# A change to a kernel

A Trainium2 kernel in Tile. Each change is traced through the code before it is run; then its result is given, and at the end why.

## The inputs

From the reference program:

~~~python
D_MODEL = 1024
BATCH = 1
SEQ = 512
DEPTH = 2
N_A_LAYERS = DEPTH // 2
N_B_LAYERS = DEPTH - N_A_LAYERS
SSM_GROUP = 16
SSM_GROUPS = D_MODEL // SSM_GROUP
SSM_STATE = 64
SSM_CHUNK = 128
DT_MIN = 1e-3
DT_MAX = 1e-1
HEAD_DIM = 64
N_HEADS = D_MODEL // HEAD_DIM
N_KV_HEADS = N_HEADS // 4
GQA_GROUP = N_HEADS // N_KV_HEADS
WINDOW = 128
ATTN_BLOCK = 128
ROPE_THETA = 500000.0
ROT_DIM = HEAD_DIM // 4
D_FF = 4 * D_MODEL
PLE_DIM = 256
RMS_EPS = 1e-6
NEG_INF = -1e30
CHUNK = 64
N_B_LAYERS_2 = DEPTH // 2
N_A_LAYERS_2 = DEPTH - N_B_LAYERS_2
SSM_EXPAND = 2
SSM_D_INNER = SSM_EXPAND * D_MODEL
SSM_HEAD_DIM = 64
SSM_HEADS = SSM_D_INNER // SSM_HEAD_DIM
SSM_GROUPS_2 = 8
SSM_HEADS_PER_GROUP = SSM_HEADS // SSM_GROUPS_2
SSM_STATE_2 = 128
SSM_CONV = 4
SSM_CONV_DIM = SSM_D_INNER + 2 * SSM_GROUPS_2 * SSM_STATE_2
SSM_IN_DIM = 2 * SSM_D_INNER + 2 * SSM_GROUPS_2 * SSM_STATE_2 + SSM_HEADS
SSD_CHUNK = CHUNK
DIFF_HEAD_DIM = 64
DIFF_V_DIM = 2 * DIFF_HEAD_DIM
def setup_inputs(seed=0):
    out = dict(first_inputs(seed))
    for name, value in second_inputs(seed + 1).items():
        if name != "x":
            out[name + "_2"] = value
    return out
def setup_inputs(seed=0):
    import zlib
    import numpy as np
    out = dict(_drawn_inputs(seed))
    spreads = {}
    factors = {'norm_mix': 4.861,
     'ssm_lambda_re': 8.0,
     'kv_norm': 8.0,
     'attn_sinks': 7.866,
     'norm_ple': 8.0,
     'a_conv_b_2': 5.488,
     'a_d_skip_2': 2.992,
     'kv_norm_g_2': 3.851,
     'b_norm_g_2': 3.664,
     'b_lambda_2': 8.0,
     'b_sub_g_2': 5.775}
    for name, (base, spread) in spreads.items():
        noise = np.random.default_rng([zlib.crc32(name.encode()), seed]).standard_normal(out[name].shape)
        drawn = base * np.exp(spread * noise) if base else spread * noise
        out[name] = __import__('jax').numpy.asarray(drawn.astype(out[name].dtype))
    for name, factor in factors.items():
        out[name] = (out[name] * factor).astype(out[name].dtype)
    return out
~~~

## The kernel

This version passes the check below. Parts that the changes do not touch are left out, as marked.

~~~python
import math
from collections import deque
from contextlib import ExitStack
import numpy as np
import concourse.bass as bass
import concourse.tile as tile
from concourse import mybir
from concourse._compat import with_exitstack
F32 = mybir.dt.float32
F32R = mybir.dt.float32r
I32 = mybir.dt.int32
ACTF = mybir.ActivationFunctionType
# ... lines 13 to 15 left out
S, D = 512, 1024
KD = D // 128
MUL, ADD, SUB, MAX, MIN = ALU.mult, ALU.add, ALU.subtract, ALU.max, ALU.min
NEG = -1e30
def constants():
# ... lines 21 to 25 left out
    cosT = np.ones((128, S), f32)
# ... lines 27 to 54 left out
class Weights:
# ... lines 56 to 63 left out
    def add(self, w, k0, kt, c0, cols, cut=128, kg=8, gain=None, early=False):
        u = len(self.units)
        self.units.append((w[k0:k0 + 128 * kt, c0:c0 + cols].rearrange("(k p) n -> p k n", p=128), kt, cols, early))
        gain = None if gain is None else (gain, k0 // 128)
# ... lines 68 to 72 left out
    def early_step(self, b, more=True):
# ... lines 74 to 81 left out
        if more and self.n_early < len(self.early):
            chunk, h = self.early[self.n_early]
            self.n_early += 1
            u, k, kn, c, cn, _ = chunk
            n = kn // 2
            raw = self.early_pool.tile([128, 512], F32, tag="eraw", name="eraw", bufs=4)
            last(nc.sync.dma_start(out=raw.rearrange("p (k n) -> p k n", k=n),
                                   in_=self.units[u][0][:, k + h * n:k + h * n + n, c:c + cn]))
# ... lines 90 to 92 left out
        if self.under_way and (len(self.under_way) > 2 or not more):
            piece, raw = self.under_way[0]
            (u, k, kn, c, cn, gain), h = piece
            if gain is not None:
                n = kn // 2
                o = self.gcol[gain[0]] + gain[1] + k + h * n
                g = self.gains[:, o:o + n].unsqueeze(2).to_broadcast([128, n, cn])
# ... lines 100 to 102 left out
            last(nc.scalar.activation(out=hi, in_=raw, func=ACTF.Copy))
            last(nc.vector.tensor_tensor(out=raw.bitcast(F32R), in0=raw, in1=hi.bitcast(F32), op=SUB))
# ... lines 105 to 118 left out
    def split_to(self, n):
        while self.split < min(n, len(self.chunks)):
            u, k, kn, c, cn, gain = chunk = self.chunks[self.split]
            self.load_to(u + self.ahead_dma)
            if self.units[u][3]:
                hi = self.hl_pool.tile([128, kn, cn], F32R, tag="whi", name="whi")
                lo = self.hl_pool.tile([128, kn, cn], F32R, tag="wlo", name="wlo")
                for i, t in enumerate((hi, lo)):
# ... lines 127 to 131 left out
            src = self.raw[u][:, k:k + kn, c:c + cn]
            if gain is not None:
                o = self.gcol[gain[0]] + gain[1] + k
                g = self.gains[:, o:o + kn].unsqueeze(2).to_broadcast([128, kn, cn])
                self.nc.gpsimd.tensor_tensor(out=src, in0=src, in1=g, op=MUL)
            hi = self.hl_pool.tile([128, kn, cn], F32R, tag="whi", name="whi")
            lo = self.hl_pool.tile([128, kn, cn], F32R, tag="wlo", name="wlo")
            self.nc.scalar.activation(out=hi, in_=src, func=ACTF.Copy)
            self.lo_eng.tensor_tensor(out=lo, in0=src, in1=hi.bitcast(F32), op=SUB)
            self.hl[self.split] = (hi, lo)
            self.split += 1
    def borrow(self, shape):
        return self.raw_pool.tile(shape, F32, tag="raw", name="lent")
    def borrow_pair(self, shape):
        return [self.hl_pool.tile(shape, F32, tag=t, name="lent") for t in ("whi", "wlo")]
# ... lines 147 to 151 left out
class Builder:
# ... lines 153 to 156 left out
    def __init__(self, ctx, tc, ins, out, dbg):
# ... lines 158 to 160 left out
        self.V, self.A, self.G, self.T = nc.vector, nc.scalar, nc.gpsimd, nc.tensor
        self.const = ctx.enter_context(tc.tile_pool(name="const", bufs=1))
        self.psum = ctx.enter_context(tc.tile_pool(name="psum", bufs=1, space=PSUM))
# ... lines 164 to 168 left out
    def add_slots(self, n, name):
        pool = self.ctx.enter_context(self.tc.tile_pool(name=name, bufs=1))
        for i in range(n):
            self.free.append((pool, f"{name}{i}"))
    def slot(self, dtype=F32, name="slot"):
        pool, tag = self.free.popleft()
        t = pool.tile([128, S], dtype, tag=tag, name=f"{name}_{self.n_slot}")
        self.n_slot += 1
        self.tag_of[id(t)] = (t, pool, tag)
        return t
    def drop(self, *tiles):
        for t in tiles:
            _, pool, tag = self.tag_of.pop(id(t))
            self.free.append((pool, tag))
    def bank(self, name="pm", ring="m"):
        self.rings[ring].rotate(-1)
        n = self.rings[ring][-1]
        return self.psum.tile([128, S], F32, tag=f"b{n}", name=name)
    def gbank(self, name="pg"):
        return self.bank(name, "g")
    def tt(self, out, a, b, op, eng=None):
        (eng or self.V).tensor_tensor(out=out, in0=a, in1=b, op=op)
    def ptt(self, out, a, b, op):
        self.G.tensor_tensor(out=out, in0=a, in1=b, op=op)
    def stt(self, out, a, s, b, op0, op1):
        self.V.scalar_tensor_tensor(out=out, in0=a, scalar=s, in1=b, op0=op0, op1=op1)
    def ts(self, out, a, s1, op0, s2=None, op1=None, eng=None):
        eng = eng or self.V
        if s2 is None:
            eng.tensor_scalar(out=out, in0=a, scalar1=s1, scalar2=None, op0=op0)
        else:
            eng.tensor_scalar(out=out, in0=a, scalar1=s1, scalar2=s2, op0=op0, op1=op1)
    def act(self, out, in_, func, **kw):
        self.A.activation(out=out, in_=in_, func=func, **kw)
    def mm(self, out, lhsT, rhs, start=True, stop=True):
        self.T.matmul(out=out, lhsT=lhsT, rhs=rhs, start=start, stop=stop)
    def tr(self, out, in_, k=128):
        self.T.transpose(out, in_, self.ident[:k, :k])
    def cload(self, name, shape, eng=None):
        t = self.const.tile(shape, F32, name=name)
        (eng or self.nc.sync).dma_start(out=t, in_=self.ins[name])
        return t
    def pair(self, src, g=None, name="x"):
        hi, lo = self.slot(F32R, name + "h"), self.slot(F32R, name + "l")
        if g is None:
            self.act(hi, src, ACTF.Copy)
            self.tt(lo, src, hi.bitcast(F32), SUB)
        else:
            self.act(hi, src, ACTF.Identity, scale=g)
            self.stt(lo, src, g, hi.bitcast(F32), MUL, SUB)
        return hi, lo
    def three(self, ps, whi, wlo, k, xh, xl, start, stop):
        self.mm(ps, whi[:, k, :], xh, start=start, stop=False)
        self.mm(ps, whi[:, k, :], xl, start=False, stop=False)
        self.mm(ps, wlo[:, k, :], xh, start=False, stop=stop)
# ... lines 224 to 237 left out
        self.V.tensor_copy(out=bits, in_=c)
        self.stt(out, p, 1.0, bits.bitcast(F32), ADD, MUL)
    def dsincos(self, so, co, x, n, pool):
        t = lambda nm: pool.tile([128, n], F32, tag="sc" + nm, name="sc" + nm, bufs=1)
# ... lines 242 to 264 left out
    def cmul(self, o_r, o_i, ar, ai, br, bi, t1, t2, t3, t4):
        self.tt(t1, ar, br, MUL)
        self.tt(t2, ai, bi, MUL)
        self.tt(t3, ar, bi, MUL)
        self.tt(t4, ai, br, MUL)
        self.tt(o_r, t1, t2, SUB)
        self.tt(o_i, t3, t4, ADD)
    def constants(self):
        V, const = self.V, self.const
        self.ident = self.cload("c_ident", [128, 128])
        self.sel2 = self.cload("c_sel2", [2, 128], self.nc.scalar)
        self.ones = const.tile([128, 128], F32, name="ones")
        V.memset(self.ones, 1.0)
        for name, eps in (("eps6", 1e-6), ("eps5", 1e-5), ("eps11", 1e-11)):
# ... lines 279 to 281 left out
    def s5(self, extra):
        nc, ins, tc = self.nc, self.ins, self.tc
        V, A, G = self.V, self.A, self.G
        with ExitStack() as cx:
            sm = cx.enter_context(tc.tile_pool(name="s5s", bufs=1))
            s2 = cx.enter_context(tc.tile_pool(name="s5t", bufs=2))
            small = lambda nm, n=32: sm.tile([128, n], F32, name=nm)
            pr = sm.tile([96, 128], F32, name="pr")
            ld = sm.tile([96, 2], F32, name="ld")
# ... lines 291 to 295 left out
            x4 = [[self.slot(F32, "x4") for _ in range(2)] for _ in range(4)]
            for i in range(2):
                for k in range(4):
                    nc.sync.dma_start(out=x4[k][i], in_=xv[:, k, 512 * i:512 * i + 512])
            b3 = lambda t: t.rearrange("p (r h) -> p r h", h=16)
            b_r, b_i, gm2, cn0, cn1, k0, k1 = (self.slot(F32, f"tmp{i}") for i in range(7))
            nc.scalar.dma_start(out=b3(gm2[0:2, :]), in_=ins["norm_mix"][0].rearrange("(r a h) -> a r h", a=2, h=16))
            nc.scalar.dma_start(out=b3(b_r), in_=ins["ssm_b_re"][0].rearrange("(r a) n h -> (a n) r h", a=2))
            nc.scalar.dma_start(out=b3(b_i), in_=ins["ssm_b_im"][0].rearrange("(r a) n h -> (a n) r h", a=2))
            gd = [self.slot(F32, f"gd{i}") for i in range(4)]
            for i in range(2):
                nc.scalar.dma_start(out=gd[i][0:1, :], in_=ins["norm_mix"][0:1, i * 512:(i + 1) * 512])
                nc.scalar.dma_start(out=gd[2 + i][0:1, :], in_=ins["ssm_d"][:, i * 512:(i + 1) * 512])
            for b, cn in enumerate((cn0, cn1)):
                for i, nm in enumerate(("ssm_c_re", "ssm_c_im")):
                    nc.sync.dma_start(
                        out=cn.rearrange("p (j i n) -> p j i n", j=4, i=2)[:, :, i, :],
                        in_=ins[nm][0].rearrange("(j g) h n -> (g h) j n", g=8)[:, 4 * b:4 * b + 4, :],
                    )
            two = lambda nm, sh: [sm.tile(sh, F32, name=f"{nm}{i}") for i in range(2)]
            ptr, pti, tz = two("ptr", [128, 4, 128]), two("pti", [128, 4, 128]), two("tz", [128, 4, 128])
            qr, qn = two("qr", [128, 4, 2, 5, 16]), two("qn", [128, 4, 2, 5, 16])
            xx = [sm.tile([128, 4, 129], F32, name=f"xx{k}") for k in range(4)]
            for i in range(2):
                for t in (ptr, pti, qr, qn, tz):
                    G.memset(t[i], 0.0)
            for t in xx:
                G.memset(t[:, :, 0:1], 0.0)
            self.W.lo_eng = G
# ... lines 325 to 338 stand in the diff
            self.tr(ps[:, :96], pr, 96)
            par = small("par", 96)
            V.tensor_copy(out=par, in_=ps[:, :96])
            lr, li = par[:, 0:32], par[:, 32:64]
            dt, mag, sn, co = small("dt"), small("mag"), small("sn"), small("co")
            zz = small("zz", 64)
            wr = sm.tile([128, 9, 32], F32, name="wr")
            wi = sm.tile([128, 9, 32], F32, name="wi")
            self.dexp(dt, par[:, 64:96], 32, s2)
            self.tt(zz.rearrange("p (a n) -> p a n", a=2), par[:, 0:64].rearrange("p (a n) -> p a n", a=2),
                    dt.unsqueeze(1).to_broadcast([128, 2, 32]), MUL)
            self.dsincos(sn, co, zz[:, 32:64], 32, s2)
            t1, t2, t3, t4 = (sm.tile([128, 64], F32, name=f"tp{i}") for i in range(4))
            self.dexp(mag, zz[:, 0:32], 32, s2)
            ar = sm.tile([128, 4, 32], F32, name="ar")
            ai = sm.tile([128, 4, 32], F32, name="ai")
            cut = lambda n: (t1[:, :n], t2[:, :n], t3[:, :n], t4[:, :n])
            self.tt(ar[:, 0, :], mag, co, MUL)
            self.tt(ai[:, 0, :], mag, sn, MUL)
            den, nr, cr, ci = small("den"), small("nr"), small("cr"), small("ci")
            self.tt(den, lr, lr, MUL)
            self.tt(t1[:, :32], li, li, MUL)
            self.tt(den, den, t1[:, :32], ADD)
            V.reciprocal(out=den, in_=den)
            self.ts(nr, ar[:, 0, :], -1.0, ADD)
            self.tt(t1[:, :32], nr, lr, MUL)
            self.tt(t2[:, :32], ai[:, 0, :], li, MUL)
            self.tt(cr, t1[:, :32], t2[:, :32], ADD)
            self.tt(cr, cr, den, MUL)
            self.tt(t1[:, :32], ai[:, 0, :], lr, MUL)
            self.tt(t2[:, :32], nr, li, MUL)
            self.tt(ci, t1[:, :32], t2[:, :32], SUB)
            self.tt(ci, ci, den, MUL)
# ... lines 372 to 394 stand in the diff
            self.cmul(ar[:, 2:4, :], ai[:, 2:4, :], ar[:, 0:2, :], ai[:, 0:2, :], b2(ar), b2(ai), *map(v2, (t1, t2, t3, t4)))
            rho = small("rho")
            self.tt(rho, mag, mag, MUL)
            self.tt(rho, rho, rho, MUL)
            apr = sm.tile([128, 32, 3], F32, name="apr")
            api = sm.tile([128, 32, 3], F32, name="api")
            aqr = sm.tile([128, 32, 4], F32, name="aqr")
            aqi = sm.tile([128, 32, 4], F32, name="aqi")
            for src, p3, q4 in ((ar, apr, aqr), (ai, api, aqi)):
                for s in range(3):
                    V.tensor_copy(out=p3[:, :, s], in_=src[:, 2 - s, :])
                V.tensor_copy(out=q4, in_=src.rearrange("p k n -> p n k"))
            p1, p2 = small("p1"), small("p2")
            a, b = co, sn
            for k in range(8):
                self.tt(p1, a, a, MUL)
                self.tt(p2, b, b, MUL)
                self.stt(wi[:, k + 1, :], a, 2.0, b, MUL, MUL)
                self.tt(wr[:, k + 1, :], p1, p2, SUB)
                a, b = wr[:, k + 1, :], wi[:, k + 1, :]
# ... lines 415 to 443 stand in the diff
                    m = 1 << k
                    bw = lambda t: t[:, 2 + k, o:o + n].unsqueeze(2).to_broadcast([128, n, m])
                    a, b = er[:, :, 0:m], ei[:, :, 0:m]
                    u, v = (t[:, 0:n * m].rearrange("p (r c) -> p r c", r=n) for t in eu)
                    self.tt(u, a, bw(wr), MUL)
                    self.tt(v, b, bw(wi), MUL)
                    self.tt(er[:, :, m:2 * m], u, v, SUB)
                    self.tt(u, a, bw(wi), MUL)
                    self.tt(v, b, bw(wr), MUL)
                    self.tt(ei[:, :, m:2 * m], u, v, ADD)
            def more_phases(o, n):
                dst = [t[:, o % 16:o % 16 + n, :] for t in ph]
# ... lines 456 to 476 stand in the diff
                v = ps.rearrange("p (r n) -> p r n", r=4)
                for dst, p0 in ((ptr[j % 2], 0), (pti[j % 2], 64)):
# ... lines 479 to 509 stand in the diff
                    for s in range(4):
                        nc.sync.dma_start(
# ... lines 512 to 517 stand in the diff
                xn = s2.tile([128, 4, 2, 4, 16], F32, tag="xn", name="xn", bufs=1)
                for s in range(4):
                    self.act(xn[:, :, :, s, :].rearrange("c r a h -> c (r a) h"),
                             xj[s].rearrange("c (g h) -> c g h", h=16), ACTF.Copy, scale=r4[:, s:s + 1])
                ps = self.gbank()
                for p in range(4):
                    self.tr(ps[:, p * 128:(p + 1) * 128], xn[:, p].rearrange("c a s h -> c (a s h)"))
                u = s2.tile([128, 4, 128], F32, tag="u", name="u")
                A.copy(out=u.rearrange("p r c -> p (r c)"), in_=ps)
                us[j] = u
            def residual(j):
                ps, h = self.gbank(), self.slot(F32, "h")
                for s in range(4):
                    self.tr(ps[:, s * 128:(s + 1) * 128], x4[s][j // 4][:, (j % 4) * 128:(j % 4) * 128 + 128])
                A.copy(out=h.rearrange("p (c s) -> p s c", s=4), in_=ps.rearrange("p (s c) -> p s c", s=4))
                self.h.append(h)
                if j % 4 == 3:
                    self.drop(*(x4[s][j // 4] for s in range(4)))
            fed = {}
            def feed(j):
                u = us[j]
                sr, si = fed[j] = self.bank("sr"), self.bank("si")
                for p in range(4):
                    self.mm(sr[:, p * 128:(p + 1) * 128], ptr[j % 2][:, p, :], u[:, p, :])
                    self.mm(si[:, p * 128:(p + 1) * 128], pti[j % 2][:, p, :], u[:, p, :])
# ... lines 543 to 574 stand in the diff
                    self.stt(x[1][:, :, k], zi[:, :, k], -1.0, e_i[:, :, k], MUL, MUL)
                self.tt(x[2], zr, e_i, MUL)
                self.tt(x[3], zi, e_r, MUL)
            self.y = []
            def outputs(j):
                ps = self.bank()
                u = us.pop(j)
                q_r, q_n, z = qr[j % 2], qn[j % 2], tz[j % 2]
                for p in range(4):
                    o = ps[:, p * 128:(p + 1) * 128]
                    q4 = lambda t: t[:, p, :, 1:5, :].rearrange("p a t h -> p a (t h)")
                    self.mm(o, u[:, p, :], z[:, p, :], True, False)
                    self.mm(o, xx[0][:, p, 0:128], q4(q_r), False, False)
                    self.mm(o, xx[1][:, p, 0:128], q4(q_r), False, False)
                    self.mm(o, xx[2][:, p, 0:128], q4(q_n), False, False)
                    self.mm(o, xx[3][:, p, 0:128], q4(q_n), False, True)
                yg = s2.tile([128, 4, 128], F32, tag="yg", name="yg", bufs=1)
                self.act(yg.rearrange("c t (g h) -> c g t h", h=16), ps.rearrange("c (g t h) -> c g t h", t=4, h=16),
                         ACTF.Gelu_apprx_tanh)
                ps = self.bank()
                for t in range(4):
                    self.tr(ps[:, t * 128:(t + 1) * 128], yg[:, t, :])
                self.y.append(self.pair(ps, name="y"))
# ... lines 598 to 609 stand in the diff
            self.W.lo_eng = V
            for j in range(8):
                turn(j)
                if j < 7:
                    feed(j + 1)
                    setup_out(j + 1)
                outputs(j)
                residual(j)
                if j < 6:
                    setup_in(j + 2)
                    inputs(j + 2)
                    if j % 2 == 0:
                        more_phases(4 * j + 8, 8)
                if j in (2, 6):
                    self.drop(kd[j // 4])
                if j < 5:
                    next(extra, None)
                if j > 3:
                    self.glu_start(j)
    def plan(self):
        W, ins = self.W, self.ins
        W.add(ins["w_ple_proj"][0], 0, 2, 0, D, cut=512)
        glu = ins["ssm_w_glu"][0]
        for m in range(0, 8, 2):
            n = len(W.chunks)
            a = W.add(glu, 0, 8, m * 128, 256)
            b = W.add(glu, 0, 8, D + m * 128, 256)
# ... lines 637 to 643 left out
        W.add(ins["w_ple_proj"][1], 0, 2, 0, D, cut=512)
# ... lines 645 to 663 left out
        for c in range(2):
            for k0 in (0, 512):
                W.add(ins["w_kv_2"], k0, 4, D + c * 512, 512, cut=512, kg=2, gain="kv2")
# ... lines 667 to 670 left out
        for k0 in (0, 512):
            W.add(ins["b_w_out_2"][0], k0, 4, 0, 512, cut=512, kg=2)
# ... lines 673 to 683 left out
    def gemm(self, n, xs, evac, lag=0, hook=None, hook_at=None, between=None):
        kt, pend, hook_at = len(xs), deque(), lag if hook_at is None else hook_at
        for m in range(n):
            ps = self.gbank()
            for k0 in range(0, kt, 8):
                if k0 and between:
                    between(m)
                whi, wlo = self.W.take()
                for k in range(8):
                    self.three(ps, whi, wlo, k, *xs[k0 + k], k0 + k == 0, k0 + k == kt - 1)
# ... lines 694 to 700 left out
    def tokens(self, xs, evac):
        cs = [self.W.take(), self.W.take()]
        for j in range(4):
            ps = self.gbank()
            t = slice(j * 128, (j + 1) * 128)
            for k in range(8):
# ... lines 707 to 709 left out
                self.mm(o, xh[:, t], whi[:, k % 4, :], k == 0, False)
                self.mm(o, xl[:, t], whi[:, k % 4, :], False, False)
                self.mm(o, xh[:, t], wlo[:, k % 4, :], False, k == 7)
            evac(j, ps[:, :256])
    def wide_tokens(self, xs, evac):
        ps = [self.gbank() for _ in range(4)]
        for k0 in range(0, 8, 2):
            whi, wlo = self.W.take()
            for j in range(4):
                t = slice(j * 128, (j + 1) * 128)
                for k in range(2):
                    xh, xl = xs[k0 + k]
                    self.mm(ps[j], xh[:, t], whi[:, k, :], k0 + k == 0, False)
                    self.mm(ps[j], xl[:, t], whi[:, k, :], False, False)
                    self.mm(ps[j], xh[:, t], wlo[:, k, :], False, k0 + k == 7)
                if k0 == 6:
                    evac(j, ps[j])
    def square_in(self, acc, x, m, g=None, last=KD - 1):
        kw = {} if g is None else {"scale": g}
        if m == 0:
            self.act(acc, x, ACTF.Square, **kw)
        else:
            t = self.slot(F32, "sq")
            self.act(t, x, ACTF.Square, **kw)
            self.tt(acc, acc, t, ADD, self.V if m == last else self.G)
            self.drop(t)
    def sums(self, acc):
        ps = self.bank("sum")
        self.mm(ps, self.ones, acc)
        self.drop(acc)
        return ps
    def rsqrt(self, acc, n, eps):
        ps = self.sums(acc)
        r = self.slot(F32, "r")
        self.act(r, ps, ACTF.Sqrt, scale=1.0 / n, bias=eps)
        self.V.reciprocal(out=r, in_=r)
# ... lines 746 to 752 left out
        self.V.tensor_scalar(out=i, in0=v.bitcast(I32), scalar1=1, scalar2=None, op0=ALU.logical_shift_right)
        self.V.tensor_scalar(out=i, in0=i, scalar1=-1.0, scalar2=1597463007.0, op0=MUL, op1=ADD)
# ... lines 755 to 761 left out
    def column(self, r):
        ps = self.bank("col")
        for j in range(4):
            self.mm(ps[:, j:j + 1], r[0:1, j * 128:(j + 1) * 128], self.ones[0:1, 0:1])
        self.n_slot += 1
        c = self.const.tile([128, 4], F32, name=f"col{self.n_slot}")
        self.V.tensor_copy(out=c, in_=ps[:, :4])
# ... lines 769 to 771 left out
    def vectors(self):
# ... lines 773 to 785 left out
        ps = self.bank()
        self.tr(ps[:, :n], rows[:n, 0:128], n)
        self.gv = self.const.tile([128, 120], F32, name="gv")
        self.W.gains, self.W.gcol = self.gv, self.gcol
        self.A.copy(out=self.gv[:, :n], in_=ps[:, :n])
# ... lines 791 to 798 left out
        for whi, wlo, ps in self.begun:
# ... lines 800 to 802 left out
    def glu(self):
# ... lines 804 to 819 left out
        for i, (_, _, ps) in enumerate(self.begun):
# ... lines 821 to 827 left out
    def mlp(self, xs, acc, name):
        r2 = []
        def hook():
            ps = self.sums(acc)
            t = self.slot(F32, "r2")
            self.ts(t, ps, 1.0 / D, MUL, 1e-6, ADD)
            self.V.reciprocal(out=t, in_=t)
# ... lines 835 to 837 left out
        self.W.early_pool = cx.enter_context(self.tc.tile_pool(name="early" + name, bufs=1))
        for hf in range(2):
            hid = []
            def up(m, ps):
# ... lines 842 to 844 left out
                self.act(hi, a, ACTF.Square)
                self.ptt(b, a, a, MUL)
                self.tt(lo, b, hi.bitcast(F32), SUB)
# ... lines 848 to 866 left out
            def half(m):
                if hf == 0 or m < 6:
                    self.W.early_step(self)
            self.gemm(8, hid, down, between=half)
# ... lines 871 to 875 left out
    def side_input(self, i):
# ... lines 877 to 883 left out
        for k in range(2):
            ps = self.bank()
            for j in range(4):
                self.tr(ps[:, j * 128:(j + 1) * 128], nat[k][:, j * 128:(j + 1) * 128])
# ... lines 888 to 890 left out
    def project(self, i, proj):
        pt = self.side_input(i)
        yield
        for whi, wlo in [self.W.take(), self.W.take()]:
            for m in range(4):
                ps = self.gbank()
                c = slice(m * 128, (m + 1) * 128)
                for k in range(2):
                    self.mm(ps, whi[:, k, c], pt[k][0], k == 0, False)
                    self.mm(ps, whi[:, k, c], pt[k][1], False, False)
                    self.mm(ps, wlo[:, k, c], pt[k][0], False, k == 1)
                t = self.slot(F32, "proj")
                self.A.copy(out=t, in_=ps)
                proj.append(t)
                yield
        for p in pt:
            self.drop(*p)
    def ple(self, proj, xs, acc, done):
        r = []
        def evac(m, ps):
# ... lines 911 to 913 left out
            self.ptt(t, t, proj[m], MUL)
# ... lines 915 to 917 left out
        self.gemm(8, xs, evac, 1, lambda: r.append(self.rsqrt(acc, D, self.eps6)))
# ... lines 919 to 921 left out
    def first_attention(self, xs, acc):
        nc, V, A, G = self.nc, self.V, self.A, self.G
        r, col = [], []
        cx = ExitStack()
        pool = cx.enter_context(self.tc.tile_pool(name="att1", bufs=3))
        one = lambda nm, sh, dt=F32: pool.tile(sh, dt, name=nm, bufs=1)
# ... lines 928 to 935 left out
        for i in range(2):
            t = self.slot(F32, "cb")
            nc.scalar.dma_start(out=t, in_=self.ins["c_band"][:, i * S:(i + 1) * S])
            A.copy(out=band[:, i, :], in_=t)
            self.drop(t)
        turned = [self.slot(F32, "turned") for _ in range(2)]
        for t in turned:
            G.memset(t, 0.0)
        n_rope = [0]
        def rope(ps):
            x, y, sw = self.slot(F32, "rx"), self.slot(F32, "ry"), turned[n_rope[0] % 2]
            n_rope[0] += 1
            A.copy(out=y, in_=ps)
# ... lines 949 to 952 left out
            self.ptt(y, sw, sinT, MUL)
# ... lines 954 to 956 left out
        half = lambda e: slice(64 * e, 64 * e + 64)
        def hook():
            r.append(self.rsqrt(acc, D, self.eps6))
            self.tt(cosT, cosT, r[0], MUL)
            self.ptt(sinT, sinT, r[0], MUL)
# ... lines 962 to 964 left out
        def evac_k(m, ps):
            x = rope(ps)
            hi, lo = self.slot(F32R, "hi"), self.slot(F32R, "lo")
            self.act(hi, x, ACTF.Copy)
            self.tt(lo, x, hi.bitcast(F32), SUB)
            for e in range(2):
                for d in range(2):
                    nc.sync.dma_start(out=kh[2 * m + e][half(d), :].bitcast(F32), in_=hi[half(e), :].bitcast(F32))
                    nc.sync.dma_start(out=kl[2 * m + e][half(d), :].bitcast(F32), in_=lo[half(e), :].bitcast(F32))
            self.drop(x, hi, lo)
        def evac_q(m, ps):
            x = rope(ps)
            lo, a, b = self.slot(F32R, "ql"), self.slot(F32R, "qs"), self.slot(F32R, "qs")
            self.act(b, x, ACTF.Copy)
            self.act(a[half(0), :], x[half(0), :], ACTF.Copy)
            self.tt(lo, x, b.bitcast(F32), SUB)
            nc.sync.dma_start(out=a[half(1), :].bitcast(F32), in_=lo[half(0), :].bitcast(F32))
            nc.sync.dma_start(out=b[half(0), :].bitcast(F32), in_=lo[half(1), :].bitcast(F32))
# ... lines 983 to 990 left out
        def probs(h):
# ... lines 992 to 996 left out
            sm = pool.tile([128, 4], F32, tag="sm", name="sm")
            sink = sinks[:, h:h + 1]
            pt = [self.slot(F32, "pr") for _ in range(2)]
            for bb in range(2):
                ps = self.bank("sc")
                self.mm(ps, self.ident_r, band[:, bb, :], True, False)
                for b in (2 * bb, 2 * bb + 1):
                    k0 = max(0, b - 1) * 128
                    o = ps[:, 256 * (b % 2):256 * (b % 2) + 256]
                    for i, k in enumerate((kh, kl)):
                        self.mm(o, qs[h][:, b * 128:(b + 1) * 128], k[kv][:, k0:k0 + 256], False, b % 2 == 1 and i == 1)
                c2 = slice(2 * bb, 2 * bb + 2)
                V.tensor_reduce(out=mx[:, c2], in_=ps.rearrange("p (b k) -> p b k", b=2), op=MAX, axis=AX.X)
                self.ts(nm[:, c2], mx[:, c2], -0.125, MUL, neg, MIN)
                for b in (2 * bb, 2 * bb + 1):
                    c = slice(256 * (b % 2), 256 * (b % 2) + 256)
                    self.act(pt[bb][:, c], ps[:, c], ACTF.Exp, scale=0.125, bias=nm[:, b:b + 1], accum_out=sm[:, b:b + 1])
            self.act(es, nm, ACTF.Exp, bias=sink)
            self.tt(sm, sm, es, ADD)
            V.reciprocal(out=sm, in_=sm)
            for b in range(4):
                c = slice(256 * (b % 2), 256 * (b % 2) + (256 if b else 128))
                self.ts(pt[b // 2][:, c], pt[b // 2][:, c], sm[:, b:b + 1], MUL)
            pr[h] = pt
            self.drop(qs[h])
        def apply(t):
            at, tp = {}, []
            order = [(b, k) for b in range(4) for k in range(2) if b or k]
            for e in range(2):
                pt = pr.pop(2 * t + e)
                for n0 in range(0, 7, 4):
                    ps, w = self.bank("pT", "x"), self.slot(F32, "pT")
                    n = min(4, 7 - n0)
                    for i in range(n):
                        b, k = order[n0 + i]
                        c = 256 * (b % 2) + (128 * k if b else 0)
                        self.tr(ps[:, i * 128:(i + 1) * 128], pt[b // 2][:, c:c + 128])
                        at[e, b, k] = w[:, i * 128:(i + 1) * 128]
                    A.copy(out=w[:, :n * 128], in_=ps[:, :n * 128])
                    tp.append(w)
                self.drop(*pt)
            po = self.bank("o", "x")
            vs = slice(64 * (t // 2), 64 * (t // 2) + 64)
            for b in range(4):
                for k in range(2):
                    for e in range(2):
                        if b or k:
                            self.mm(po[half(e), b * 128:(b + 1) * 128], vt[b - 1 + k][:, vs], at[e, b, k], b == 0 or k == 0, k == 1)
# ... lines 1045 to 1058 left out
        self.W.lo_eng = G
        n = self.V_AT
        self.gemm(n, xs, step)
        self.tokens(xs, lambda j, ps: self.act(vt[j], ps, ACTF.Copy, scale=col[0][:, j:j + 1]))
# ... lines 1063 to 1087 left out
    def mamba(self, xs, acc1, acc2):
        nc, ins, V, A, G, const = self.nc, self.ins, self.V, self.A, self.G, self.const
# ... lines 1090 to 1093 left out
        ps = self.bank()
        self.tr(ps[:, 0:128], rows[0][:, 0:128])
        self.tr(ps[:, 128:160], rows[1][0:32, 0:128], 32)
        self.act(cw, ps[:, :160], ACTF.Copy, scale=0.5)
# ... lines 1098 to 1101 left out
        for i, nm in enumerate(("a_dt_bias_2", "a_a_log_2")):
# ... lines 1103 to 1108 left out
        ps = self.bank()
        self.mm(ps[:, :16], self.sel2, dk)
        V.tensor_copy(out=dsk, in_=ps[:, :16])
        with ExitStack() as cx:
            pool = cx.enter_context(self.tc.tile_pool(name="ssd", bufs=1))
            tok = pool.tile([128, 3, 4, 32], F32, name="tok")
            edb = pool.tile([128, 4, 32], F32, name="edb")
            acs = cx.enter_context(self.tc.tile_pool(name="acs", bufs=1, space=bass.MemoryType.DRAM)).tile([32, S], F32, name="acs")
            rr = []
            def hook():
                self.stt(acc2, acc1, 1e-5, acc2, MUL, ADD)
                rr.append(self.rsqrt(acc2, D, self.eps11))
            def scale_h():
                a = self.rsqrt(acc1, D, self.eps6)
                for m in range(KD):
                    self.stt(self.h[m], self.h[m], self.g("fin", m), a, MUL, MUL)
                self.drop(a)
            def evac_dt(ps):
                raw, rows = self.slot(F32, "dtr"), self.slot(F32, "rows")
                self.tt(raw[0:32, :], ps[0:32, :], rr[0][0:32, :], MUL)
                pt = self.bank()
                for c in range(4):
                    self.tr(pt[:, c * 32:(c + 1) * 32], raw[0:32, c * 128:(c + 1) * 128], 32)
                own = self.slot(F32, "dt")
                e, z, y, ad = (own[:, 128 * i:128 * i + 128] for i in range(4))
                v = lambda t: t.rearrange("p (c h) -> p c h", c=4)
                of = lambda i: hd[:, i, :].unsqueeze(1).to_broadcast([128, 4, 32])
                t = tok[:, 0].rearrange("p c h -> p (c h)")
                self.tt(v(t), v(pt[:, 0:128]), of(0), ADD)
# ... lines 1138 to 1140 left out
                V.reciprocal(out=z, in_=z)
# ... lines 1142 to 1150 left out
                pa = self.bank()
                for c in range(4):
                    self.mm(pa[0:32, c * 128:(c + 1) * 128], v(ad)[:, c, :], self.tri)
                A.copy(out=rows[0:32, :], in_=pa[0:32, :])
                nc.sync.dma_start(out=acs, in_=rows[0:32, :])
                pt = self.bank()
                self.mm(pt[:, 128:256], self.ones, ad)
                for c in range(4):
                    self.tr(pt[:, c * 32:(c + 1) * 32], rows[0:32, c * 128:(c + 1) * 128], 32)
                a = tok[:, 1].rearrange("p c h -> p (c h)")
                V.tensor_copy(out=a, in_=pt[:, 0:128])
                self.act(edb.rearrange("p c h -> p (c h)"), pt[:, 128:256], ACTF.Exp)
                self.tt(e, pt[:, 128:256], a, SUB)
                self.act(e, e, ACTF.Exp)
                self.tt(tok[:, 2].rearrange("p c h -> p (c h)"), e, t, MUL)
                self.drop(raw, rows, own)
# ... lines 1167 to 1170 left out
            def conv(t, ps):
                y = self.slot(F32, "cy")
                w = lambda j: cw[:, 32 * j + t:32 * j + t + 1]
                self.act(y, ps, ACTF.Identity, scale=w(3), bias=cw[:, 128 + t:129 + t])
# ... lines 1175 to 1339 left out
    def second_attention(self, xs, acc):
        nc, ins, V, A, G, const = self.nc, self.ins, self.V, self.A, self.G, self.const
# ... lines 1342 to 1347 left out
        V.tensor_reduce(out=lam[:, 0:2], in_=lamw[:, 0:2, :], op=ADD, axis=AX.X)
# ... lines 1349 to 1356 left out
        V.tensor_copy(out=dist, in_=t)
# ... lines 1358 to 1362 left out
        ks = [[self.slot(F32R, "ks") for _ in range(2)] for _ in range(8)]
# ... lines 1364 to 1388 left out
        def probs(h):
            ws = []
            mx = pool.tile([128, 2, 4], F32, tag="mx2", name="mx2")
            sm = pool.tile([128, 2, 4], F32, tag="sm2", name="sm2")
            for i in range(2):
                w = [self.slot(F32, "pr") for _ in range(3)]
                for js in ((0, 1), (2,), (3,)):
                    bank = self.bank("sc")
# ... lines 1397 to 1404 left out
                    for j in js:
                        b, o = where[j]
                        nk = 128 * (j + 1)
                        self.act(w[b][:, o:o + nk], bank[:, o:o + nk], ACTF.Exp, scale=0.125, bias=mx[:, i, j:j + 1],
                                 accum_out=sm[:, i, j:j + 1])
# ... lines 1410 to 1413 left out
            for j in range(4):
                b, o = where[j]
                nk = 128 * (j + 1)
                p0, p1 = ws[0][b][:, o:o + nk], ws[1][b][:, o:o + nk]
# ... lines 1418 to 1421 left out
        def apply(h):
# ... lines 1423 to 1442 left out
            ss = pool.tile([128, 4], F32, tag="ss2", name="ss2")
# ... lines 1444 to 1495 left out
        ss = pool.tile([128, 4, 3], F32, name="ssf", bufs=1)
# ... lines 1497 to 1524 left out
def block_kernel(ctx: ExitStack, tc: tile.TileContext, ins, out, dbg=None):
# ... lines 1526 to 1560 left out
    s1, s2, xm = b.slot(F32, "acc"), b.slot(F32, "acc"), []
# ... lines 1562 to 1577 left out
def kernel(**inputs):
# ... lines 1579 to 1582 left out
    for name, a in [(n, inputs[n]) for n in _INS] + list(constants().items()):
        a = np.ascontiguousarray(a)
        arrays[f"in_{name}_dram"] = a
        ins[name] = nc.dram_tensor(f"in_{name}_dram", a.shape, mybir.dt.from_np(a.dtype), kind="ExternalInput").ap()
# ... lines 1587 to 1591 left out
~~~

## The check

Each version is built for the chip and then run in the instruction-level simulator with its race detector on. The run must end, and the outputs must be finite and agree with the reference within bounds. A version can fail by a data race, a semaphore race, a deadlock, NaN or inf, wrong values, a read of memory that it has not written, or a refusal by the build. The simulator fills memory that was never written with NaN and refuses most reads of bytes that still belong to an earlier tile. Tile gives a tile its slot at its first write; tiles of one tag take their slots in the order in which the code first writes them, while other ready work may be reordered; a deadlock over slots is found when the kernel is built.

## Change 1, to the kernel above

~~~diff
--- before.py
+++ after.py
@@ -325,14 +325,13 @@
             self.W.split_to(2)
             lent = self.W.borrow([128, 4, 512])
             eu = [lent[:, 0, 256 * k:256 * k + 256] for k in range(2)]
-            rw = [lent[:, 1 + k, :] for k in range(3)]
+            zz4 = lent[:, 2:4, :].rearrange("p s (k r c) -> p s k r c", k=2, r=4)
             ph = self.W.borrow_pair([128, 16, 64])
             first = [sm.tile([128, 32, 16], F32, name=f"first{i}") for i in range(2)]
             G.memset(first[0][:, :, 0:1], 1.0)
             G.memset(first[1][:, :, 0:1], 0.0)
-            rt = two("rt", [128, 4, 64])
-            for t in rt:
-                G.memset(t[:, :, 0:1], 0.0)
+            rt = sm.tile([128, 2, 4, 64], F32, name="rt")
+            G.memset(rt[:, :, :, 0:1], 0.0)
             V.tensor_copy(out=pr[64:96, :].rearrange("p (a n) -> p a n", a=2),
                           in_=ld[64:96, :].unsqueeze(2).to_broadcast([32, 2, 64]))
             ps = self.bank()
@@ -372,23 +371,22 @@
             gb = self.bank()
             self.mm(gb, self.sel2, gm2[0:2, :])
             junk = self.slot(F32, "junk")
-            bbr = sm.tile([128, 32, 16], F32, name="bbr")
-            bbi = sm.tile([128, 32, 16], F32, name="bbi")
-            A.copy(out=junk, in_=gb)
-            self.ptt(b_r, b_r, junk, MUL)
-            self.ptt(b_i, b_i, junk, MUL)
-            def bbar(o, n, eng):
+            bb = sm.tile([128, 32, 3, 16], F32, name="bb")
+            bbr, bbi = bb[:, :, 0, :], bb[:, :, 1, :]
+            def bbar(o, n):
                 s = slice(o, o + n)
                 bc = lambda t: t[:, s].unsqueeze(2).to_broadcast([128, n, 16])
                 br, bi = b3(b_r)[:, s, :], b3(b_i)[:, s, :]
                 t, u = b3(junk)[:, s, :], bbi[:, s, :]
-                self.tt(t, br, bc(cr), MUL, eng)
-                self.tt(u, bi, bc(ci), MUL, eng)
-                self.tt(bbr[:, s, :], t, u, SUB, eng)
-                self.tt(t, br, bc(ci), MUL, eng)
-                self.tt(u, bi, bc(cr), MUL, eng)
-                self.tt(u, t, u, ADD, eng)
-            bbar(0, 8, V)
+                for x in (br, bi):
+                    self.tt(x, x, b3(gb)[:, s, :], MUL)
+                self.tt(t, br, bc(cr), MUL)
+                self.tt(u, bi, bc(ci), MUL)
+                self.tt(bbr[:, s, :], t, u, SUB)
+                self.tt(t, br, bc(ci), MUL)
+                self.tt(u, bi, bc(cr), MUL)
+                self.tt(u, t, u, ADD)
+                self.act(bb[:, s, 2, :], bbr[:, s, :], ACTF.Copy, scale=-1.0)
             self.cmul(ar[:, 1, :], ai[:, 1, :], ar[:, 0, :], ai[:, 0, :], ar[:, 0, :], ai[:, 0, :], *cut(32))
             b2 = lambda t: t[:, 1:2, :].to_broadcast([128, 2, 32])
             v2 = lambda t: t.rearrange("p (k n) -> p k n", k=2)
@@ -415,29 +413,6 @@
             hop = [small(f"hop{i}") for i in range(2)]
             self.tt(hop[0], rho, wr[:, 8, :], MUL)
             self.tt(hop[1], rho, wi[:, 8, :], MUL)
-            ss, r4 = small("ss", 8), small("r4", 4)
-            for j in range(KD):
-                self.act(k0, x4[j % 4][j // 4], ACTF.Square, accum_out=ss[:, 2 * (j % 4) + j // 4:2 * (j % 4) + j // 4 + 1])
-            ss2 = ss.rearrange("p (s i) -> p s i", i=2)
-            self.tt(r4, ss2[:, :, 0], ss2[:, :, 1], ADD)
-            self.act(r4, r4, ACTF.Sqrt, scale=1.0 / D, bias=self.eps6)
-            V.reciprocal(out=r4, in_=r4)
-            c_r = sm.tile([128, 32, 16], F32, name="c_r")
-            c_i = sm.tile([128, 32, 16], F32, name="c_i")
-            for b, cn in enumerate((cn0, cn1)):
-                ps = self.bank()
-                for j in range(4):
-                    self.tr(ps[:, j * 128:(j + 1) * 128], cn[:, j * 128:(j + 1) * 128])
-                v = ps.rearrange("p (r a h) -> p r a h", a=2, h=16)
-                for dst, p0 in ((c_r, 0), (c_i, 64)):
-                    for a in range(2):
-                        A.copy(out=dst[64 * a:64 * a + 64, 16 * b:16 * b + 16, :], in_=v[p0:p0 + 64, :, a, :])
-            kd = (k0, k1)
-            for i in range(2):
-                self.ptt(gd[i][0:1, :], gd[i][0:1, :], gd[2 + i][0:1, :], MUL)
-                gb = self.bank()
-                self.mm(gb[:16, :], self.ones[0:1, :16], gd[i][0:1, :])
-                self.tt(b3(kd[i][:16, :]), b3(gb[:16, :]), self.ident[:16, :16].unsqueeze(1).to_broadcast([16, 32, 16]), MUL)
             def phases(dst, o, n, ks):
                 er, ei = dst
                 for k in ks:
@@ -456,21 +431,21 @@
                 for d, f in zip(dst, first):
                     A.copy(out=d[:, :, 0:16], in_=f[:, o:o + n, :])
                 phases(dst, o, n, range(4, 6))
-            ab = lambda t, j, n: t[:, 4 * j:4 * j + 4, :].unsqueeze(3).to_broadcast([128, 4, n, 16])
-            hb = lambda t, j, n: t[:, 4 * j:4 * j + 4, :].unsqueeze(2).to_broadcast([128, 4, n, 16])
-            pw = lambda g="pw": [s2.tile([128, 4, 4, 16], F32, tag=f"{g}{k}", name=f"{g}{k}", bufs=1) for k in range(2)]
+            def maps(out, pows, vec, j, n, part_first):
+                w = [s2.tile([128, 4, 4, 32], F32, tag=f"pw{k}", name=f"pw{k}", bufs=1)[:, :, 0:n, :] for k in range(2)]
+                sl = slice(4 * j, 4 * j + 4)
+                for k in range(2):
+                    self.tt(w[k], pows[k][:, sl, :].unsqueeze(3).to_broadcast([128, 4, n, 32]),
+                            vec[:, sl, k:k + 2, :].rearrange("p r i h -> p r (i h)").unsqueeze(2).to_broadcast([128, 4, n, 32]), MUL)
+                if part_first:
+                    for i in range(2):
+                        self.tt(out[:, :, i], w[0][:, :, :, 16 * i:16 * i + 16], w[1][:, :, :, 16 * i:16 * i + 16], SUB)
+                else:
+                    self.tt(out, w[0], w[1], SUB)
             def setup_in(j):
-                sl = slice(4 * j, 4 * j + 4)
-                pt = s2.tile([128, 4, 2, 4, 16], F32, tag="pt", name="pt")
-                A.copy(out=pt[:, :, 0, 3, :], in_=bbr[:, sl, :])
-                A.copy(out=pt[:, :, 1, 3, :], in_=bbi[:, sl, :])
-                w = [x[:, :, 0:3, :] for x in pw("pg")]
-                self.ptt(w[0], ab(apr, j, 3), hb(bbr, j, 3), MUL)
-                self.ptt(w[1], ab(api, j, 3), hb(bbi, j, 3), MUL)
-                self.ptt(pt[:, :, 0, 0:3, :], w[0], w[1], SUB)
-                self.ptt(w[0], ab(apr, j, 3), hb(bbi, j, 3), MUL)
-                self.ptt(w[1], ab(api, j, 3), hb(bbr, j, 3), MUL)
-                self.ptt(pt[:, :, 1, 0:3, :], w[0], w[1], ADD)
+                pt = s2.tile([128, 4, 2, 4, 16], F32, tag="pt", name="pt", bufs=1)
+                A.copy(out=pt[:, :, :, 3], in_=bb[:, 4 * j:4 * j + 4, 0:2, :])
+                maps(pt[:, :, :, 0:3], (apr, api), bb, j, 3, True)
                 ps = self.gbank()
                 for p in range(4):
                     self.tr(ps[:, p * 128:(p + 1) * 128], pt[:, p].rearrange("p a s h -> p (a s h)"))
@@ -479,31 +454,23 @@
                     for a in range(2):
                         A.copy(out=dst[64 * a:64 * a + 64, :, 64 * a:64 * a + 64], in_=v[p0:p0 + 64, :, 64 * a:64 * a + 64])
             def setup_out(j):
-                sl = slice(4 * j, 4 * j + 4)
-                w = pw()
                 q_r, q_n, z = qr[j % 2], qn[j % 2], tz[j % 2]
-                fr = s2.tile([128, 4, 5, 16], F32, tag="fr", name="fr", bufs=1)
-                fi = s2.tile([128, 4, 5, 16], F32, tag="fi", name="fi", bufs=1)
-                A.copy(out=fr[:, :, 0, :], in_=c_r[:, sl, :])
-                A.copy(out=fi[:, :, 0, :], in_=c_i[:, sl, :])
-                self.tt(w[0], ab(aqr, j, 4), hb(c_r, j, 4), MUL)
-                self.tt(w[1], ab(aqi, j, 4), hb(c_i, j, 4), MUL)
-                self.tt(fr[:, :, 1:5, :], w[0], w[1], SUB)
-                self.tt(w[0], ab(aqr, j, 4), hb(c_i, j, 4), MUL)
-                self.tt(w[1], ab(aqi, j, 4), hb(c_r, j, 4), MUL)
-                self.tt(fi[:, :, 1:5, :], w[0], w[1], ADD)
+                f = s2.tile([128, 4, 5, 2, 16], F32, tag="f", name="f", bufs=1)
+                A.copy(out=f[:, :, 0], in_=cc[:, 4 * j:4 * j + 4, 0:2, :])
+                maps(f[:, :, 1:5].rearrange("p r t i h -> p r t (i h)"), (aqr, aqi), cc, j, 4, False)
                 for a in range(2):
                     h = slice(64 * a, 64 * a + 64)
-                    A.copy(out=q_r[h, :, a], in_=fr[h])
-                    A.activation(out=q_n[h, :, a], in_=fi[h], func=ACTF.Copy, scale=-1.0)
+                    A.copy(out=q_r[h, :, a], in_=f[h, :, :, 0, :])
+                    A.activation(out=q_n[h, :, a], in_=f[h, :, :, 1, :], func=ACTF.Copy, scale=-1.0)
                 ps = self.gbank()
                 for p in range(4):
                     o = ps[:16, p * 128:(p + 1) * 128]
                     k4 = lambda t: t[:, p, :, 0:4, :].rearrange("p a t h -> p a (t h)")
                     self.mm(o, bbr[:, 4 * j + p, :], k4(q_r), True, False)
                     self.mm(o, bbi[:, 4 * j + p, :], k4(q_n), False, True)
-                ks = s2.tile([16, 4, 2, 4, 16], F32, tag="ks", name="ks", bufs=1)
-                A.copy(out=ks.rearrange("p r a t h -> p (r a t h)"), in_=ps[:16, :])
+                own = self.slot(F32, "ks")
+                ks = own[0:16, :].rearrange("p (r a t h) -> p r a t h", r=4, a=2, t=4)
+                A.copy(out=own[0:16, :], in_=ps[:16, :])
                 kz = ks[:, :, :, 0, :].rearrange("p r a h -> p (r a) h")
                 self.ptt(kz, kz, b3(kd[j // 4][:16, :])[:, 8 * (j % 4):8 * (j % 4) + 8, :], ADD)
                 for a in range(2):
@@ -512,6 +479,7 @@
                             out=z[64 * a + 16 * s:64 * a + 16 * s + 16, :, 64 * a + 16 * s:64 * a + 64],
                             in_=ks[:, :, a, 0:4 - s, :].rearrange("p r t h -> p r (t h)"),
                         )
+                self.drop(own)
             us = {}
             def inputs(j):
                 xj = [x4[s][j // 4][:, 128 * (j % 4):128 * (j % 4) + 128] for s in range(4)]
@@ -543,32 +511,30 @@
             def turn(j):
                 sr, si = fed.pop(j)
                 o, q = 4 * (j % 4), slice(4 * j, 4 * j + 4)
-                A.copy(out=rt[j % 2][:, :, 1:64], in_=rho[:, q].unsqueeze(2).to_broadcast([128, 4, 63]))
+                for k in range(2):
+                    A.copy(out=rt[:, k, :, 1:64], in_=rho[:, q].unsqueeze(2).to_broadcast([128, 4, 63]))
                 e_r, e_i = (t[:, o:o + 4, :].unsqueeze(2).to_broadcast([128, 4, 2, 64]) for t in ph)
                 sr, si = (t.rearrange("p (r s c) -> p r s c", r=4, s=2) for t in (sr, si))
-                z = [t.rearrange("p (s r c) -> p s r c", s=2, r=4) for t in rw]
-                zr, t, zi = (t.rearrange("p s r c -> p r s c") for t in z)
-                def scan(z, half):
-                    w = z[:, half].rearrange("p r c -> p (r c)")
-                    V.tensor_tensor_scan(out=w, data0=rt[j % 2].rearrange("p r c -> p (r c)"), data1=w, initial=0.0, op0=MUL, op1=ADD)
+                zr, zi = (zz4[:, :, k].rearrange("p s r c -> p r s c") for k in range(2))
+                t = lent[:, 1, :].rearrange("p (s r c) -> p r s c", s=2, r=4)
+                def scan(half):
+                    w = lent[:, 2 + half, :]
+                    V.tensor_tensor_scan(out=w, data0=rt.rearrange("p k r c -> p (k r c)"), data1=w, initial=0.0, op0=MUL, op1=ADD)
                 self.tt(zr, sr, e_r, MUL)
                 self.tt(t, si, e_i, MUL)
                 self.tt(zr, zr, t, ADD)
-                scan(z[0], 0)
                 self.tt(zi, si, e_r, MUL)
                 self.tt(t, sr, e_i, MUL)
                 self.tt(zi, zi, t, SUB)
-                scan(z[2], 0)
-                ri = lent[:, 1:4:2, :].rearrange("p k (s r c) -> p k s r c", s=2, r=4)
-                ends, begins = ri[:, :, 0, :, 63], ri[:, :, 1, :, 0]
+                scan(0)
+                ends, begins = zz4[:, 0, :, :, 63], zz4[:, 1, :, :, 0]
                 c1, c2 = (t[:, 0:8].rearrange("p (k r) -> p k r", k=2) for t in (t1, t2))
                 self.tt(c1, ends, hop[0][:, q].unsqueeze(1).to_broadcast([128, 2, 4]), MUL)
                 self.tt(c2, ends, hop[1][:, q].unsqueeze(1).to_broadcast([128, 2, 4]), MUL)
                 self.tt(begins, begins, c1, ADD)
                 self.tt(begins[:, 0, :], begins[:, 0, :], c2[:, 1, :], SUB)
                 self.tt(begins[:, 1, :], begins[:, 1, :], c2[:, 0, :], ADD)
-                scan(z[0], 1)
-                scan(z[2], 1)
+                scan(1)
                 x = [t[:, :, 1:129].rearrange("p r (s c) -> p r s c", s=2) for t in xx]
                 self.tt(x[0], zr, e_r, MUL)
                 for k in range(2):
@@ -598,12 +564,35 @@
             self.h = []
             phases(first, 0, 32, range(4))
             more_phases(0, 4)
+            bbar(0, 8)
             setup_in(0)
+            ss, r4 = small("ss", 8), small("r4", 4)
+            for j in range(KD):
+                self.act(k0, x4[j % 4][j // 4], ACTF.Square, accum_out=ss[:, 2 * (j % 4) + j // 4:2 * (j % 4) + j // 4 + 1])
+            ss2 = ss.rearrange("p (s i) -> p s i", i=2)
+            self.tt(r4, ss2[:, :, 0], ss2[:, :, 1], ADD)
+            self.act(r4, r4, ACTF.Sqrt, scale=1.0 / D, bias=self.eps6)
+            V.reciprocal(out=r4, in_=r4)
             inputs(0)
             feed(0)
-            bbar(8, 24, G)
+            cc = sm.tile([128, 32, 3, 16], F32, name="cc")
+            for b, cn in enumerate((cn0, cn1)):
+                ps = self.bank()
+                for j in range(4):
+                    self.tr(ps[:, j * 128:(j + 1) * 128], cn[:, j * 128:(j + 1) * 128])
+                v = ps.rearrange("p (r a h) -> p r a h", a=2, h=16)
+                for i, p0, sc in ((0, 0, 1.0), (1, 64, 1.0), (2, 0, -1.0)):
+                    for a in range(2):
+                        self.act(cc[64 * a:64 * a + 64, 16 * b:16 * b + 16, i, :], v[p0:p0 + 64, :, a, :], ACTF.Copy, scale=sc)
+            kd = (k0, k1)
+            for i in range(2):
+                self.ptt(gd[i][0:1, :], gd[i][0:1, :], gd[2 + i][0:1, :], MUL)
+                gb = self.bank()
+                self.mm(gb[:16, :], self.ones[0:1, :16], gd[i][0:1, :])
+                self.tt(b3(kd[i][:16, :]), b3(gb[:16, :]), self.ident[:16, :16].unsqueeze(1).to_broadcast([16, 32, 16]), MUL)
+            setup_out(0)
+            bbar(8, 24)
             self.drop(b_r, b_i, gm2, cn0, cn1, junk, *gd)
-            setup_out(0)
             setup_in(1)
             inputs(1)
             more_phases(4, 4)
~~~

### Trace

1. The hunks, in order.
 - Hunk 1: `rw` becomes `zz4`, a view of `lent[:, 2:4, :]`. `rt` becomes one tile [128,2,4,64], with its first column zeroed by `G`.
 - Hunk 2: `bbr`/`bbi` become views of `bb` [128,32,3,16]. The copy of `gb` into `junk` and the two products are gone. `bbar` now reads `b3(gb)` itself, runs its `tt` calls on V, and writes a negated third plane with `self.act`.
 - Hunk 3: the `ss`/`r4`, `c_r`/`c_i` and `kd` blocks leave this place.
 - Hunk 4: `maps` replaces the `ptt`/`tt` groups. Tag `pt` has bufs=1, and the `pw` tags hold [128,4,4,32].
 - Hunk 5: `setup_out` uses one tile `f` and a slot `own` in place of tag `ks`.
 - Hunk 6: `self.drop(own)`.
 - Hunk 7: `turn` makes one scan of 512 elements per half.
 - Hunk 8: new order: `bbar(0, 8)`, `setup_in(0)`, r4, `inputs(0)`, `feed(0)`, `cc`, the `kd` loop, `setup_out(0)`, `bbar(8, 24)`, drops.

2. Scan layout. `lent[:, 2:4, :]` as `p s (k r c)` gives 2·4·64 = 512 elements per s. `scan(half)` takes `lent[:, 2 + half, :]`, which is k, r, c, and `rt` flattened has the same order. Does state leak from the real part to the imaginary part? At c = 0 the factor is 0 from `G.memset(rt[:, :, :, 0:1], 0.0)`, so each (k, r) run restarts. The copies in `turn` fill columns 1..63 for both k. `t` is `lent[:, 1, :]`, apart from s rows 2 and 3. Every element of row 2 and row 3 is written by `zr` and `zi` before `scan(0)`. This closes.

3. Carry. `ends = zz4[:, 0, :, :, 63]` is [128,2,4], and `begins = zz4[:, 1, :, :, 0]` has the same shape. `c1` and `c2` match it. `scan(1)` runs after the update of `begins`. The real part gets hop0·re − hop1·im and the imaginary part hop0·im + hop1·re, as before. With one `rt`, the copy for turn j+1 must wait for the scan of turn j. Both are tile accesses that Tile orders. No fault.

4. `maps` for `setup_in`. k = 0 multiplies `apr` by planes (bbr, bbi), and k = 1 multiplies `api` by planes (bbi, −bbr). The difference is apr·bbr − api·bbi for i = 0 and apr·bbi + api·bbr for i = 1. These are the old formulas. Shapes: `w[k]` is [128,4,3,32], the slice 16i:16i+16 is [128,4,3,16], and `out[:, :, i]` is [128,4,3,16]. For `setup_out`, n = 4 and f[:, :, 1:5] flattened is [128,4,4,32], equal to w. The third plane of `cc` is written with sc = −1.0 from p0 = 0, so it is −c_r. The signs are right.

5. First writes before `setup_in(0)` and `setup_out(0)`. `bbar(0, 8)` fills all three planes of `bb` for rows 0..7, and `setup_in(0)` reads rows 0..3. `cc` is filled for both b before `setup_out(0)`, and `kd` is bound before that call. In `bb[:, s, 2, :]`, s is a slice, so the target is [128,n,16], equal to the source. `r4` is made before `inputs(0)`. Closed.

6. Space per partition. `bb` and `cc` add 2·(6144 − 4096) = 4096 B. `rt` stays at 2048. `pw` is now 2·2048 against 4·1024 before, no change. `f` is 2560 against 2·1280. `pt` loses one buffer of 2048 and `ks` loses 2048. The net is 0 B.

7. Is there a slot for `own`? At `setup_out(0)` the slots held within `s5` are x4 8, tmp 7, gd 4 and junk 1, that is 20, and `own` makes 21. Later in the passing code, after `outputs(3)` and the `h` of `residual(3)`, there are x4 8, y 8, h 4 and kd[1] 1, that is also 21. The pool therefore covers this, leaving aside what `extra` or a caller holds. The later calls of `setup_out` come at points with fewer held slots. The reuse of `own` after its drop goes through its tag, so the DMA reads of `ks` come first. No fault is shown.

8. Is V allowed to read `gb` in `self.tt(x, x, b3(gb)[:, s, :], MUL)`? The Trainium skill's PSUM page limits a VectorE instruction to one tensor input from PSUM. Here x is in SBUF and only `gb` is in PSUM. The operands are legal.

9. Which tile does `gb` name in each call? At the definition of `bbar`, `gb = self.bank()` is followed by `self.mm(gb, self.sel2, gm2[0:2, :])`, with output [128,512] over all 128 partitions. `bbar` has no parameter for it, so `gb` is a free variable of `s5`, looked up when the call runs. `bbar(0, 8)` is called before any other binding: it reads groups 0..7 of the gain bank, all written. That call is right.

10. Now the `kd` loop, moved to stand after `feed(0)`:
 `for i in range(2): ... gb = self.bank()`
 `self.mm(gb[:16, :], self.ones[0:1, :16], gd[i][0:1, :])`
 Its indentation puts it in the body of `s5`, not in a nested def, so it rebinds the same variable. After i = 1, `gb` is the second `kd` bank tile, with only partitions 0..15 written. Then come `setup_out(0)` and `bbar(8, 24)`. `setup_out` assigns `ps`, not `gb`, so nothing restores the gain tile. Does `bbar(8, 24)` touch more than 16 partitions? s = slice(8, 32), `br` is `b3(b_r)[:, 8:32, :]` over 128 partitions, and `b3(gb)[:, s, :]` is likewise [128,24,16]. Partitions 16..127 of this tile have no writer. Those bytes either were never written or belong to the earlier tile on that bank.

11. Did the old code suffer from this? Its `bbar` body does not name `gb`: `A.copy(out=junk, in_=gb)` right after the matmul filled `junk`, and the two products took the gains from it before `bbar`. It has no read of `gb` after the rebinding, so that read is new.

12. Could a schedule avoid it? The name is resolved while Python traces, so the instruction itself names the wrong tile. Reordering cannot change that. Even partitions 0..15 would carry the norm_mix·ssm_d row in place of the gain, which is a wrong value too. Before this read, the other new steps (2 to 8) showed no stop. The later bank rotation does not matter for the original gain tile, whose last reader is in `bbar(0, 8)`.

13. Weighing. The certain fault is the read of 112 unwritten partitions of the rebound `gb` by the first multiply of `bbar(8, 24)`. Its consequences, wrong values or NaN in `bb` rows 8..31, come after that read. The simulator refuses bytes of an earlier tile, and if the bank was never used there, the read is still of unwritten memory. The forecast is a failure by a read of memory that this tile never wrote.

Verdict before the run: it reads memory that it has not written, or goes out of bounds (chance of passing: 3 in 100).

### Result

The version read memory that it had not written, or went out of bounds.

~~~text
RuntimeError: Attempt to read data for psum tensor pm_486 (id: 10) accessed memory that's potentially conflicting with
  - si_449 (line 186, id: 6)
~~~

## Trying a fix

Step 10 found this fault. The message's `pm_486` is the rebound `gb`, the second bank of the `kd` loop. `si_449`, returned by line 186 in `bank`, is the earlier tile on its bytes. A repair must run `bbar(8, 24)` before that rebinding.

~~~diff
--- before.py
+++ after.py
@@ -576,4 +576,5 @@
             inputs(0)
             feed(0)
+            bbar(8, 24)
             cc = sm.tile([128, 32, 3, 16], F32, name="cc")
             for b, cn in enumerate((cn0, cn1)):
@@ -592,5 +593,4 @@
                 self.tt(b3(kd[i][:16, :]), b3(gb[:16, :]), self.ident[:16, :16].unsqueeze(1).to_broadcast([16, 32, 16]), MUL)
             setup_out(0)
-            bbar(8, 24)
             self.drop(b_r, b_i, gm2, cn0, cn1, junk, *gd)
             setup_in(1)
~~~

Both `bbar` calls now read the gain bank, whose 128 partitions the matmul with `self.sel2` wrote. Only `sr` and `si` are taken from ring m before the last read, so the `cc` and `kd` banks come after it and no wait on a later read is added. Slot order and space are unchanged. The remaining risk is a second fault in `maps`, the joined scan or the `own` slot, which the failed read hid; the trace of their shapes and signs makes that unlikely. Chance of passing: 87 in 100.

The patched version passed the check.

The run confirms that with `bbar(8, 24)` traced ahead of the `kd` loop every check passes; the patched version was not run on a chip. The patch cures the fault. It gives up the place of `bbar(8, 24)` behind `setup_out(0)` on V. "A repair must run `bbar(8, 24)` before that rebinding" is too strong: another name for the bank in the `kd` loop would also end the rebinding, though that was not run.

## Why change 1 failed

`gb` is a variable of `s5`, looked up when `bbar` is called, so the tile read is the one bound last in the code's order. The rules are Python's name lookup and the simulator's refusal of another tile's bytes.

In the first kernel `A.copy(out=junk, in_=gb)` had taken the gains before any rebinding, and its `bbar` never named `gb`. A chip would be harmed (not run): partitions 0 to 15 hold norm_mix·ssm_d products and the rest leftovers.

The trace in hindsight. Steps 9 and 10 decided it. Step 12 rightly rules out any schedule that avoids it.

Step 7 is false in "The later calls of `setup_out` come at points with fewer held slots". At j = 6, before `setup_out(7)`, x4 4, y 12, h 6 and kd 1 are held, 23 against 20, leaving aside `extra` and `glu_start`. The conclusion survives, since after `outputs(6)` and the `h` of `residual(6)` the first kernel holds x4 4, y 14, h 7 and kd 1, 26. The pool size is left out. The patched version changes none of these counts.

Step 10 left open whether the bytes were unwritten or another tile's; the message settles the latter. The byte sums of step 6 recount to a net of 0.

To carry over. When a nested helper starts to read an outer variable, or when its calls or blocks that bind that name are moved, list every rebinding of the name up to each call. Check that the tile then bound is the one meant, and that it is written over everything that the helper reads.
